# A change to a kernel

A Trainium2 kernel in Tile. Each change is traced through the code before it is run; then its result is given, and at the end why.

## The inputs

From the reference program:

~~~python
D_MODEL = 1024
BATCH = 1
SEQ = 512
DEPTH = 1
DN_HEADS = 8
DN_HEAD_DIM = 128
DN_DIM = DN_HEADS * DN_HEAD_DIM
DN_CHUNK = 64
CONV_WIDTH = 4
SGU_GROUPS = 8
SGU_GROUP_DIM = 128
SGU_DIM = SGU_GROUPS * SGU_GROUP_DIM
SGU_CHUNK = 128
N_GROUPS = 4
EXPERTS_PER_GROUP = 4
N_EXPERTS = N_GROUPS * EXPERTS_PER_GROUP
TOP_K_IN_GROUP = 2
EXPERT_FF = 256
DEEPNORM_ALPHA = (2.0 * DEPTH) ** 0.25
DEEPNORM_BETA = (8.0 * DEPTH) ** -0.25
LN_EPS = 1e-5
NORM_EPS = 1e-6
PROJ_SIZES = (3 * DN_DIM, DN_DIM, DN_HEADS, DN_HEADS, 2 * SGU_DIM, D_MODEL, D_MODEL)
PROJ_DIM = sum(PROJ_SIZES)
kernel_name = "hybrid_deltanet_sgu_hmoe_deepnorm"
_drawn_inputs = setup_inputs
def setup_inputs(seed: int = 0) -> dict:
    key = jax.random.key(seed)
    ks = jax.random.split(key, 24)
    f32 = jnp.float32
    nrm = lambda k, shape, scale: jax.random.normal(k, shape, f32) * scale
    dt = jnp.exp(jax.random.uniform(ks[4], (DEPTH, DN_HEADS), f32,
                                    minval=float(np.log(1e-3)), maxval=float(np.log(1e-1))))
    return {
        "x": nrm(ks[0], (BATCH, SEQ, D_MODEL), 1.0),
        "w_in": nrm(ks[1], (DEPTH, D_MODEL, PROJ_DIM), D_MODEL ** -0.5),
        "conv_w": nrm(ks[2], (DEPTH, CONV_WIDTH, 3 * DN_DIM), CONV_WIDTH ** -0.5),
        "a_log": jnp.log(jax.random.uniform(ks[3], (DEPTH, DN_HEADS), f32, minval=1.0, maxval=16.0)),
        "dt_bias": dt + jnp.log(-jnp.expm1(-dt)),
        "dn_norm_g": 1.0 + nrm(ks[5], (DEPTH, DN_HEAD_DIM), 0.1),
        "w_dn_out": nrm(ks[6], (DEPTH, DN_DIM, D_MODEL), DN_DIM ** -0.5),
        "sgu_ln_g": 1.0 + nrm(ks[7], (DEPTH, SGU_DIM), 0.1),
        "sgu_ln_b": nrm(ks[8], (DEPTH, SGU_DIM), 0.02),
        "spatial_w": nrm(ks[9], (DEPTH, SGU_GROUPS, SGU_CHUNK, SGU_CHUNK), 0.05),
        "spatial_b": 1.0 + nrm(ks[10], (DEPTH, SGU_GROUPS, SGU_CHUNK), 0.1),
        "w_sgu_out": nrm(ks[11], (DEPTH, SGU_DIM, D_MODEL), SGU_DIM ** -0.5),
        "w_out": nrm(ks[12], (DEPTH, D_MODEL, D_MODEL), D_MODEL ** -0.5 * DEEPNORM_BETA),
        "ln1_g": 1.0 + nrm(ks[13], (DEPTH, D_MODEL), 0.1),
        "ln1_b": nrm(ks[14], (DEPTH, D_MODEL), 0.02),
        "router_group_w": nrm(ks[15], (DEPTH, D_MODEL, N_GROUPS), D_MODEL ** -0.5),
        "router_group_b": nrm(ks[16], (DEPTH, N_GROUPS), 0.01),
        "router_expert_w": nrm(ks[17], (DEPTH, D_MODEL, N_EXPERTS), D_MODEL ** -0.5),
        "router_expert_b": nrm(ks[18], (DEPTH, N_EXPERTS), 0.01),
        "expert_w_gate": nrm(ks[19], (DEPTH, N_EXPERTS, D_MODEL, EXPERT_FF), D_MODEL ** -0.5),
        "expert_w_up": nrm(ks[20], (DEPTH, N_EXPERTS, D_MODEL, EXPERT_FF), D_MODEL ** -0.5),
        "expert_w_down": nrm(ks[21], (DEPTH, N_EXPERTS, EXPERT_FF, D_MODEL), EXPERT_FF ** -0.5 * DEEPNORM_BETA),
        "ln2_g": 1.0 + nrm(ks[22], (DEPTH, D_MODEL), 0.1),
        "ln2_b": nrm(ks[23], (DEPTH, D_MODEL), 0.02),
    }
def setup_inputs(seed=0):
    import zlib
    import numpy as np
    out = dict(_drawn_inputs(seed))
    spreads = {}
    factors = {'dn_norm_g': 2.798,
     'sgu_ln_g': 5.025,
     'sgu_ln_b': 45.889,
     'spatial_b': 2.847,
     'router_group_b': 26.886,
     'router_expert_b': 29.559,
     'ln2_b': 2.925}
    for name, (base, spread) in spreads.items():
        noise = np.random.default_rng([zlib.crc32(name.encode()), seed]).standard_normal(out[name].shape)
        drawn = base * np.exp(spread * noise) if base else spread * noise
        out[name] = __import__('jax').numpy.asarray(drawn.astype(out[name].dtype))
    for name, factor in factors.items():
        out[name] = (out[name] * factor).astype(out[name].dtype)
    return out
~~~

## The kernel

This version passes the check below. Parts that the changes do not touch are left out, as marked.

~~~python
import math
from contextlib import ExitStack
import numpy as np
import concourse.bass as bass
import concourse.tile as tile
from concourse import mybir
from concourse._compat import with_exitstack
F32 = mybir.dt.float32
F32R = mybir.dt.float32r
F16 = mybir.dt.float16
BF16 = mybir.dt.bfloat16
I32 = mybir.dt.int32
# ... lines 13 to 15 left out
D = 1024
S = 512
NT = 4
H = 8
KT = 8
NE = 16
FF = 256
ALPHA = 2.0 ** 0.25
LN_EPS = 1e-5
NORM_EPS = 1e-6
NEG = -1e30
CAP = 128
NBLK = S // CAP
COLS = {"q": 0, "k": 1024, "v": 2048, "z": 3072, "ab": 4096, "u": 4112, "vs": 5136, "gdn": 6160, "gsgu": 7184}
@with_exitstack
def body(ctx: ExitStack, tc: tile.TileContext, P: dict, out, dbg=None):
    nc = tc.nc
    dbg = dbg or {}
    V, A, G, T, SP = nc.vector, nc.scalar, nc.gpsimd, nc.tensor, nc.sync
    psA = ctx.enter_context(tc.tile_pool(name="psA", bufs=4, space=bass.MemoryType.PSUM))
    psB = ctx.enter_context(tc.tile_pool(name="psB", bufs=4, space=bass.MemoryType.PSUM))
    dram = ctx.enter_context(tc.tile_pool(name="dram", bufs=1, space=bass.MemoryType.DRAM))
# ... lines 38 to 40 left out
    first = nc.sbuf_base
# ... lines 42 to 52 left out
    def reg(kb, *shape, dt=F32):
        n = int(np.prod(shape))
        o = int(round(kb * 256))
        assert o + n <= n_all, (kb, shape)
        return shaped(place(o, n, dt), shape)
# ... lines 58 to 62 left out
    def pa():
        t = psA.tile([128, 512], F32, name="pa")
        return t
    def pb():
        t = psB.tile([128, 512], F32, name="pb")
        return t
    def v3(ap, b=128):
        return ap.rearrange("p (a b) -> p a b", b=b)
# ... lines 71 to 77 left out
    def cst(*shape, dt=F32, parts=128):
        ap, coff[0] = carve(coff[0], shape, dt, parts)
        return ap
    def temps(kb, limit_kb):
        o = [int(kb * 256)]
        def get(*shape, dt=F32, parts=128):
            ap, o[0] = carve(o[0], shape, dt, parts)
            assert o[0] <= limit_kb * 256, (kb, o)
            return ap
        return get
    et = temps(168, 184)
    jp = et(128, dt=I32)
    G.iota(jp, pattern=[[1, 128]], base=0, channel_multiplier=-1)
    ident = cst(128)
    V.tensor_scalar(ident, jp, 0.0, None, op0=ALU.is_equal)
    def bcast(src_ap, n):
        return bass.AP(tensor=src_ap.tensor, offset=src_ap.offset, ap=[[0, 128], [1, n]])
    def brow(al, src_ap, n):
        t = al(n)
        SP.dma_start(t, bcast(src_ap, n))
        return t
    XR = reg(104, NT, D)
    XHI = regr(0, KT, S)
    XLO = regr(16, KT, S)
    x_in = P["x"][0].rearrange("(i p) d -> p i d", p=128)
    for hh in range(2):
        for i in range(NT):
            SP.dma_start(XR[:, i, hh * 512:hh * 512 + 512], x_in[:, i, hh * 512:hh * 512 + 512])
    w_in = P["w_in"][0]
    K = tc.keep_in_program_order
# ... lines 108 to 110 left out
    def split(raw, lo, hi, eng=V, pin=lambda ins: ins):
        pin(A.activation(hi, raw, AF.Copy))
        pin(eng.tensor_tensor(lo, raw, f_(hi), ALU.subtract))
    def wfetch(src):
        i = wcnt[0]
        wcnt[0] += 1
        raw, lo = both(WRAW[i % 3], KT, 256)
        SP.dma_start(raw, src.rearrange("(k p) n -> p k n", p=128))
        return raw, lo, i
    def wload(src, eng=V, fetched=None):
        raw, lo, i = fetched or wfetch(src)
        hi = regr(WHI[i % 2], KT, 256)
        if fetched is None:
            split(raw, lo, hi, eng)
        else:
            for n in range(2):
                ks = slice(n * KT // 2, (n + 1) * KT // 2)
                split(raw[:, ks], lo[:, ks], hi[:, ks], eng, K)
        return hi, lo
    def wcol(name, cch):
        return w_in[:, COLS[name] + cch * 256:COLS[name] + (cch + 1) * 256]
    wab, wabl = both(183, KT, 16)
    wabh = et(KT, 16, dt=F32R)
    SP.dma_start(wab, w_in[:, COLS["ab"]:COLS["ab"] + 16].rearrange("(k p) n -> p k n", p=128))
    w_k0 = wfetch(wcol("k", 0))
    alog = brow(et, P["a_log"][0], 8)
    dtb = brow(et, P["dt_bias"][0], 8)
    rows = et(128)
    for o, nm in ((0, "conv_w"), (96, "sgu_ln_g"), (104, "sgu_ln_b"), (112, "ln1_g"), (120, "ln1_b")):
        v = P[nm][0]
        v = v.rearrange("j (n c) -> (j n) c", c=128) if nm == "conv_w" else v.rearrange("(n c) -> n c", c=128)
        SP.dma_start(rows[o:o + v.shape[0]], v)
    mixer_only = coff[0]
    ng_b = brow(cst, P["dn_norm_g"][0], 128)
    upper = et(128)
    V.tensor_scalar(upper, jp, 0.0, None, op0=ALU.is_ge)
    ones = cst(128)
    V.memset(ones, 1.0)
    def warm(n):
        p = pb()
        for _ in range(n):
            K(T.matmul(p[:, 0:128], ones, ones, start=True, stop=True))
    warm(8)
    for k in range(KT):
        p = pa()
        for i in range(NT):
            T.transpose(p[:, i * 128:(i + 1) * 128], XR[:, i, k * 128:(k + 1) * 128], ident)
# ... lines 158 to 167 stand in the diff
        for k in range(KT):
            mm3(p, whi[:, k, j * 128:(j + 1) * 128], wlo[:, k, j * 128:(j + 1) * 128],
                XHI[:, k, :] if rh is None else rh(k), XLO[:, k, :] if rl is None else rl(k),
                k == 0, k == KT - 1)
        return p
    def tok_tile(w, i, lh=None, ll=None):
        whi, wlo = w
        p = pa()
        ts = slice(i * 128, (i + 1) * 128)
        for k in range(KT):
            mm3(p[:, :256], (XHI if lh is None else lh)[:, k, ts], (XLO if ll is None else ll)[:, k, ts],
                whi[:, k, :], wlo[:, k, :], k == 0, k == KT - 1)
        return p[:, :256]
    HC = (H, NT)
    split(wab, wabl, wabh, V, K)
    w_k0 = wload(None, V, w_k0)
    p = pa()
    for k in range(KT):
        mm3(p[:16], wabh[:, k, :], wabl[:, k, :], XHI[:, k, :], XLO[:, k, :], k == 0, k == KT - 1)
    p2 = pb()
    T.transpose(p2[:, :128], rows, ident)
    A.activation(colT, p2[:, :128], AF.Copy)
    abT = et(S, parts=16)
    A.activation(abT, p[:16], AF.Copy)
    p = pb()
    pab = p[:, :64].rearrange("p (c a) -> p a c", a=16)
    for i in range(NT):
        T.transpose(p[:, i * 16:(i + 1) * 16], abT[:, i * 128:(i + 1) * 128], ident[:16, :16])
    B8 = lambda ap: ap[:, :, None].to_broadcast([128, H, NT])
    magic = cst(1, dt=I32)
    G.iota(magic, pattern=[[0, 1]], base=0x5f3759df, channel_multiplier=0)
    early = [coff[0]]
    beta = cst(*HC)
    A.activation(beta, pab[:, 8:16], AF.Sigmoid)
    sx, se, su, sl = (et(*HC) for _ in range(4))
    V.tensor_tensor(sx, pab[:, 0:8], B8(dtb), ALU.add)
    A.activation(se, sx, AF.Abs)
    A.activation(se, se, AF.Exp, scale=-1.0)
    V.tensor_scalar(su, se, 1.0, None, op0=ALU.add)
# ... lines 207 to 209 left out
    V.tensor_scalar(su, su, 1.0, None, op0=ALU.subtract)
    V.tensor_tensor(su, se, su, ALU.subtract)
    V.tensor_tensor(sl, sl, su, ALU.add)
    V.scalar_tensor_tensor(sl, sx, 0.0, sl, op0=ALU.max, op1=ALU.add)
# ... lines 214 to 217 left out
    p = pb()
    T.matmul(p[:, 0:32], upper, gfl, start=True, stop=True)
    T.matmul(p[:, 32:64], ones, gfl, start=True, stop=True)
# ... lines 221 to 223 left out
    ngc, nG, Gc, GL, kd = (cst(*HC) for _ in range(5))
# ... lines 225 to 228 left out
    V.tensor_tensor(kd, gl, gc, ALU.subtract)
    A.activation(kd, kd, AF.Exp)
    p = pb()
    T.transpose(p[:32, :128], gc.rearrange("p a b -> p (a b)"), ident)
    gcT = et(128, parts=32)
    V.tensor_copy(gcT, p[:32, :128])
    gcd = dram.tile([32, 128], F32, name="gcd")
    SP.dma_start(gcd, gcT)
    QK = reg(136, NT, H, 128)
    DM = QK
    for c in range(NT):
        src = bass.AP(tensor=gcd.tensor, offset=gcd.offset + c * 128, ap=[[0, 128], [NT * 128, H], [1, 128]])
        SP.dma_start(DM[:, c], src)
        G.affine_select(out=DM[:, c], in_=DM[:, c], compare_op=ALU.is_ge, fill=NEG, base=0, pattern=[[0, 8], [1, 128]],
# ... lines 243 to 260 left out
        A.activation(acc, p, AF.Copy, scale=wc(3))
# ... lines 262 to 269 left out
    for cch in range(4):
# ... lines 271 to 329 left out
    V.tensor_scalar(rs, rs, 0.5, None, op0=ALU.mult)
    for cch in range(4):
# ... lines 332 to 346 left out
    for cch in range(4):
# ... lines 348 to 361 left out
        at, xm = AT[:, c, hs], XM[:, c, hs]
# ... lines 363 to 395 left out
        for hh in range(2):
# ... lines 397 to 434 left out
    for cch in range(4):
# ... lines 436 to 444 left out
        V.tensor_scalar(yi, ti, 1, None, op0=ALU.logical_shift_right)
# ... lines 446 to 462 left out
        for hh in range(2):
# ... lines 464 to 470 left out
    for cch in range(4):
# ... lines 472 to 476 left out
    for cch in range(4):
# ... lines 478 to 485 left out
    G.affine_select(out=WSR, in_=WSR, compare_op=ALU.is_ge, fill=0.0, base=0, pattern=[[0, 8], [-1, 128]],
                    channel_multiplier=1)
    for hh in range(2):
# ... lines 489 to 493 left out
    for hh in range(2):
# ... lines 495 to 500 left out
    st, mv = cst(NT, 4, 6), cst(NT, 2)
    lnt, rst, lna, nmr = (cst(NT) for _ in range(4))
    def ln_part(ap, i, n, parts):
        w = D // parts
        V.bn_stats(st[:, i, n], ap[:, n * w:(n + 1) * w])
# ... lines 506 to 537 left out
    YHI = regr(104, 8, S)
    YLO = regr(152, 8, S)
    SIG = [reg(184, S), reg(186, S)]
    YT = [reg(188, S), reg(190, S)]
    HT = reg(120, NT, D)
    for i in range(NT):
        SP.dma_start(HT[:, i, :], x_in[:, i, :])
    for cch in range(4):
# ... lines 546 to 550 left out
        w2 = wload(P["w_dn_out"][0][:, cols])
        for j in range(2):
            p = chan_tile(w2, j, lambda k: OHI[:, :, k], lambda k: OLO[:, :, k])
            V.tensor_tensor(YT[j], p, SIG[j], ALU.mult)
        w3 = wload(wcol("gsgu", cch))
        for j in range(2):
            p = chan_tile(w3, j)
            A.activation(SIG[j], p, AF.Sigmoid)
        w4 = wload(P["w_sgu_out"][0][:, cols])
        for j in range(2):
            n = cch * 2 + j
            p = chan_tile(w4, j, lambda k: GHI[:, k], lambda k: UG[k][1])
            V.tensor_tensor(SIG[j], p, SIG[j], ALU.mult)
            G.tensor_tensor(YT[j], YT[j], SIG[j], ALU.add)
            A.activation(YHI[:, n], YT[j], AF.Copy)
            V.tensor_tensor(YLO[:, n], YT[j], f_(YHI[:, n]), ALU.subtract)
    GR_RAW = [0, 8, 16, 24, 72, 80, 88, 96, 136, 144, 168, 176, 104, 112, 64]
    GR_HI = [56, 32, 40, 48]
    order = []
    for e in range(NE + 1):
        if e < NE:
# ... lines 572 to 575 left out
    def eload(n):
        if n >= len(order):
            return
        e, part = order[n]
        kb = GR_RAW[n % len(GR_RAW)]
        if part < 2:
            raw, lo = both(kb, 4, 512)
            ks = slice(part * 512, part * 512 + 512)
            SP.dma_start(raw[:, :, 0:FF], P["expert_w_gate"][0][e][ks].rearrange("(k p) f -> p k f", p=128))
            SP.dma_start(raw[:, :, FF:512], P["expert_w_up"][0][e][ks].rearrange("(k p) f -> p k f", p=128))
        else:
            raw, lo = both(kb, 2, D)
            SP.dma_start(raw, P["expert_w_down"][0][e].rearrange("(k p) d -> p k d", p=128))
        raws[order[n]] = raw, lo
    def esplit(n, eng=None):
        if n >= len(order):
            return
        e, part = order[n]
        raw, lo = raws[order[n]]
        kb = GR_HI[n % len(GR_HI)]
        hi = regr(kb, 4, 512) if part < 2 else regr(kb, 2, D)
        ready[order[n]] = hi, lo
        halves = (slice(0, 2), slice(2, 4)) if part < 2 else (slice(0, 1), slice(1, 2))
        for s in halves:
            K(A.activation(hi[:, s], raw[:, s], AF.Copy))
        def rest(eng):
            for s in halves:
                K(eng.tensor_tensor(lo[:, s], raw[:, s], f_(hi[:, s]), ALU.subtract))
        if eng == "later":
            return rest
        rest(eng or (V if part < 2 or e > 13 else G))
    LNR = reg(184, 2, D)
    def ln_rows(gname, bname, dst):
        SP.dma_start(dst[:, 0], bcast(P[gname][0], D))
        SP.dma_start(dst[:, 1], bcast(P[bname][0], D))
    ln_rows("ln1_g", "ln1_b", LNR)
    wr = reg(192, KT, 20)
    SP.dma_start(wr[:, :, 0:4], P["router_group_w"][0].rearrange("(k p) n -> p k n", p=128))
    SP.dma_start(wr[:, :, 4:20], P["router_expert_w"][0].rearrange("(k p) n -> p k n", p=128))
    late = temps(early[0] / 256, early[1] / 256)
    rb = late(20)
    SP.dma_start(rb[:, 0:4], bcast(P["router_group_b"][0], 4))
    SP.dma_start(rb[:, 4:20], bcast(P["router_expert_b"][0], 16))
    wrs = late(2, 20)
    wrg = cst(KT, 20)
    V.tensor_tensor(wrg, wr, colT[:, 120:128, None].to_broadcast([128, KT, 20]), ALU.mult)
    V.tensor_reduce(wrs[:, 1], wrg.rearrange("p k n -> p n k"), axis=AX.X, op=ALU.add)
    V.tensor_tensor(wrg, wr, colT[:, 112:120, None].to_broadcast([128, KT, 20]), ALU.mult)
    V.tensor_reduce(wrs[:, 0], wrg.rearrange("p k n -> p n k"), axis=AX.X, op=ALU.add)
    p = pb()
    T.matmul(p[:, 0:40], ones, wrs, start=True, stop=True)
    gsb = late(2, 20)
# ... lines 628 to 651 stand in the diff
    ones_b = late(128, dt=BF16)
    V.memset(ones_b, 1.0)
    iof, irb, pid = late(16), late(128, dt=BF16), late(1)
    G.iota(iof, pattern=[[1, 16]], base=0, channel_multiplier=0, allow_small_or_imprecise_dtypes=True)
    G.iota(irb, pattern=[[1, 128]], base=0, channel_multiplier=0, allow_small_or_imprecise_dtypes=True)
    G.iota(pid, pattern=[[0, 1]], base=0, channel_multiplier=1, allow_small_or_imprecise_dtypes=True)
    below, places = late(4, 4), late(2, 4)
    G.iota(below, pattern=[[1, 4], [-1, 4]], base=0, channel_multiplier=0, allow_small_or_imprecise_dtypes=True)
    V.tensor_scalar(below, below, 0.0, None, op0=ALU.is_gt)
    G.iota(places, pattern=[[1, 2], [1, 4]], base=-3, channel_multiplier=0, allow_small_or_imprecise_dtypes=True)
    eps1 = late(1)
    G.memset(eps1, LN_EPS)
# ... lines 664 to 673 stand in the diff
        A.activation(b, b, AF.Identity, scale=rst[:, i:i + 1], bias=nmr[:, i:i + 1])
# ... lines 675 to 694 stand in the diff
        V.tensor_reduce(ra, cmp, axis=AX.X, op=ALU.add)
        V.tensor_reduce(rb_, cmp.rearrange("p g j k -> p g k j"), axis=AX.X, op=ALU.add)
        V.tensor_tensor(ra, ra, rb_, ALU.subtract)
# ... lines 698 to 754 stand in the diff
            esplit(nxt[0])
            nxt[0] += 1
    NL = 12
    sli, idx, gsl = cst(NT, 2, dt=I32), cst(16, dt=I32), cst(16)
    rke = cst(NE - NL, NT)
    rkv = rke.rearrange("p e i -> p i e")
    def rank_tokens(dst, ro):
        p = pb()
        for i in range(NT):
            for n in range(2):
                for m in range(2):
                    T.matmul(p[:, 0:16], ro[:, i, n], TE[:, i, n, m], start=i + n + m == 0,
                             stop=i == NT - 1 and n + m == 2)
        V.tensor_copy(dst, p[:, 0:16])
    rank_tokens(idx, RO)
    p = pb()
    for i in range(NT):
        T.matmul(p[:, 0:16], ones_b, EA[:, i], start=i == 0, stop=i == NT - 1)
    cmx = rt(1)
    V.tensor_reduce(cmx, p[:, 0:16], axis=AX.X, op=ALU.max)
    cmi = cst(1, dt=I32)
    V.tensor_copy(cmi, cmx)
    XG = [reg(o, D) for o in (184, 188, 192, 160, 164)]
    def gather(e):
        if e < NE:
            return G.indirect_dma_start(out=XG[e % 5], out_offset=None, in_=hD,
                                        in_offset=bass.IndirectOffsetOnAxis(ap=idx[:, e:e + 1], axis=0))
# ... lines 782 to 787 stand in the diff
    V.tensor_tensor(ge, lg[:, :, 0:4], gm[:, :, None].to_broadcast([128, NT, 4]), ALU.subtract)
    A.activation(ge, ge, AF.Exp)
    V.tensor_reduce(pg, ge, axis=AX.X, op=ALU.add)
    V.tensor_scalar(pg, pg, ALPHA, None, op0=ALU.mult)
    ml, e2, t1, eid, s32 = rt(NT, 2), rt(NT), rt(NT), cst(NT, 2), rt(NT, 2, 16)
    V.tensor_tensor(s32, EO, lg[:, :, None, 4:20].to_broadcast([128, NT, 2, 16]), ALU.mult)
    V.tensor_reduce(ml, s32, axis=AX.X, op=ALU.add)
    V.tensor_tensor(e2, ml[:, :, 1], ml[:, :, 0], ALU.subtract)
    A.activation(e2, e2, AF.Exp)
    V.scalar_tensor_tensor(t1, e2, 1.0, pg, op0=ALU.add, op1=ALU.mult)
    V.reciprocal(gt[:, :, 0], t1)
# ... lines 799 to 885 stand in the diff
    V.scalar_tensor_tensor(slf, eid, float(CAP), rk2, op0=ALU.mult, op1=ALU.add)
    V.scalar_tensor_tensor(slf, ovr, float(ZROW), slf, op0=ALU.mult, op1=ALU.add)
    V.tensor_scalar(sli, slf, float(ZROW), None, op0=ALU.min)
    rs4 = cst(NT, NE - NL, 2)
    V.tensor_tensor(rs4.rearrange("p i e n -> p i n e"), EO[:, :, :, NL:NE],
                    rk2[:, :, :, None].to_broadcast([128, NT, 2, NE - NL]), ALU.mult)
    V.tensor_reduce(rkv, rs4, axis=AX.X, op=ALU.add)
    V.scalar_tensor_tensor(rkv, EA[:, :, NL:NE], -1.0, rkv, op0=ALU.add, op1=ALU.add)
    XGH, XGL = regr(152, KT, 128), regr(156, KT, 128)
    SGB, FHH = cst(FF), cst(2, 128, dt=F32R)
    FHL = carve(mixer_only, (2, 128), F32R)[0]
    yD = dram.tile([ZROW + 1, D], F32, name="yD")
    Y_LAST = [(regr(o, D), regr(o + 4, D)) for o in (136, 144, 168, 176)]
    OHT = [regr(o, S) for o in (188, 190, 192, 194)]
    def turn(e, hh):
        if e >= NE:
            return
        p = pb()
        for u in range(4):
            k = hh * 4 + u
            K(T.transpose(p[:, u * 128:(u + 1) * 128], XG[e % 5][:, k * 128:(k + 1) * 128], ident))
        hs = slice(hh * 4, hh * 4 + 4)
        K(A.activation(XGH[:, hs], v3(p), AF.Copy))
        K(V.tensor_tensor(XGL[:, hs], v3(p), f_(XGH[:, hs]), ALU.subtract))
    pgu = {}
    used = [0]
    def kmm3(*args):
        K(T.matmul(args[0], args[1], args[3], start=args[5], stop=False))
        K(T.matmul(args[0], args[1], args[4], start=False, stop=False))
        K(T.matmul(args[0], args[2], args[3], start=False, stop=args[6]))
    def gate_up(e, part):
        if e >= NE:
            return
        if part == 0:
            pgu[e] = pa()
        wh, wl = ready[(e, part)]
        for k in range(4):
            kk = part * 4 + k
            kmm3(pgu[e], XGH[:, kk], XGL[:, kk], wh[:, k], wl[:, k], kk == 0, kk == KT - 1)
        used[0] += 1
        eload(used[0] - 1 + len(GR_RAW))
    def down(e, n):
        wh, wl = ready[(e, 2)]
        p = pa()
        ns = slice(n * 512, (n + 1) * 512)
        for f in range(2):
            kmm3(p, FHH[:, f], FHL[:, f], wh[:, f, ns], wl[:, f, ns], f == 0, f == 1)
        if n == 1:
            used[0] += 1
            eload(used[0] - 1 + len(GR_RAW))
        w_ = gsl[:, e:e + 1]
        yo = XG[(e + 2) % 5]
        if e >= NL:
            yh, yl = Y_LAST[e - NL]
            K(A.activation(yh[:, ns], p, AF.Copy, scale=w_))
            K(V.scalar_tensor_tensor(yl[:, ns], p, w_, f_(yh[:, ns]), op0=ALU.mult, op1=ALU.subtract))
        elif n == 0:
            K(V.tensor_scalar(yo[:, ns], p, w_, None, op0=ALU.mult))
        else:
            K(A.activation(yo[:, ns], p, AF.Copy, scale=w_))
            SP.dma_start(yD[e * CAP:(e + 1) * CAP], yo)
    def swiglu(e):
        if e < NE:
            K(A.activation(SGB, pgu[e][:, 0:FF], AF.Silu))
            K(V.tensor_tensor(SGB, SGB, pgu[e][:, FF:512], ALU.mult))
    acc = {}
    def rows_of_last(i, n, ms, pool=pb):
        if ms[0] == 0:
            acc[i, n] = pool()
        for m in ms:
            for y in Y_LAST[m]:
                K(T.matmul(acc[i, n], OHT[m][:, i * 128:(i + 1) * 128], y[:, n * 512:(n + 1) * 512],
                           start=m == 0 and y is Y_LAST[m][0], stop=m == NE - NL - 1 and y is Y_LAST[m][1]))
    EPS2 = LN_EPS / ALPHA ** 2
    eps2 = cst(1)
    G.memset(eps2, EPS2)
# ... lines 962 to 974 stand in the diff
    turn(1, 1)
    swiglu(0)
    splits()
    rkD = dram.tile([(NE - NL) * NT, 128], F32, name="rkD")
    p = pb()
    T.transpose(p[:(NE - NL) * NT, :128], rke.rearrange("p e i -> p (e i)"), ident)
    rkT = cst(128, parts=(NE - NL) * NT)
    A.activation(rkT, p[:(NE - NL) * NT, :128], AF.Copy)
    SP.dma_start(rkD, rkT)
    for e in range(NE):
        gate_up(e + 1, 0)
        if e < NE - 2:
            splits()
        p = pb()
        for f in range(2):
            K(T.transpose(p[:, f * 128:(f + 1) * 128], SGB[:, f * 128:(f + 1) * 128], ident))
        K(A.activation(FHH, v3(p[:, 0:256]), AF.Copy))
        K(V.tensor_tensor(FHL, v3(p[:, 0:256]), f_(FHH), ALU.subtract))
        turn(e + 2, 0)
        if e == NE - 1:
            rows_of_last(1, 0, (0, 1))
        gate_up(e + 1, 1)
        splits()
        turn(e + 2, 1)
        gather(e + 5)
        if e == NL - 2:
            OHR = reg(24, NE - NL, NT, 128)
            SP.dma_start(OHR, bass.AP(tensor=rkD.tensor, offset=rkD.offset,
                                      ap=[[0, 128], [NT * 128, NE - NL], [128, NT], [1, 128]]))
        swiglu(e + 1)
        splits()
        down(e, 0)
        down(e, 1)
        if e == NE - 2:
            rows_of_last(0, 0, (0, 1))
            rows_of_last(0, 1, (0, 1))
        if e == NL:
            YG = [[reg(o + 4 * n, D) for n in range(2)] for o in (72, 80, 88, 96)]
            for i in range(NT):
                for n in range(2):
                    K(G.indirect_dma_start(out=YG[i][n], out_offset=None, in_=yD,
                                           in_offset=bass.IndirectOffsetOnAxis(ap=sli[:, i, n:n + 1], axis=0)))
            for i in range(NT):
                for n in range(2):
                    K(G.tensor_tensor(HT[:, i], HT[:, i], YG[i][n], ALU.add))
        if e == NL:
            for m in range(NE - NL):
                K(V.tensor_scalar(OHT[m], OHR[:, m].rearrange("p i t -> p (i t)"), pid, None, op0=ALU.is_equal))
        if e == NE - 3:
            LNR2 = reg(160, 2, D)
            ln_rows("ln2_g", "ln2_b", LNR2)
    out_v = out.rearrange("b (i p) d -> p (b i) d", p=128)
    lsm, lnm, lss, lsd = cst(NT, 2), cst(NT), cst(NT), cst(NT)
    K(A.activation(lsd[:, 0:1], eps2, AF.Sqrt))
    JUNK = reg(32, NT, D)
    def total(i):
        for n in range(2):
            h_ = HT[:, i, n * 512:(n + 1) * 512]
            K(V.scalar_tensor_tensor(h_, acc[i, n], 1.0, h_, op0=ALU.mult, op1=ALU.add, accum_out=lsm[:, i, n:n + 1]))
        K(V.tensor_scalar(lnm[:, i:i + 1], lsm[:, i, 0:1], lsm[:, i, 1:2], -1.0 / D, op0=ALU.add, op1=ALU.mult))
        K(A.activation(JUNK[:, i], HT[:, i], AF.Square, bias=lnm[:, i:i + 1], accum_out=lss[:, i:i + 1]))
        K(A.activation(lsd[:, i:i + 1], lss[:, i:i + 1], AF.Sqrt, scale=1.0 / D, bias=eps2))
    def inv_std(i):
        c = slice(i, i + 1)
        K(V.tensor_scalar(lnt[:, c], lss[:, c], -0.5 / D, -0.5 * EPS2, op0=ALU.mult, op1=ALU.add))
        K(V.reciprocal(rst[:, c], lsd[:, c]))
        K(V.tensor_scalar(lna[:, c], rst[:, c], rst[:, c], lnt[:, c], op0=ALU.mult, op1=ALU.mult))
        K(V.tensor_scalar(rst[:, c], lna[:, c], 1.5, rst[:, c], op0=ALU.add, op1=ALU.mult))
        K(V.tensor_tensor(nmr[:, c], lnm[:, c], rst[:, c], ALU.mult))
    def half1(i, w):
        a = HT[:, i, 0:w]
        K(V.scalar_tensor_tensor(a, a, lnm[:, i:i + 1], LNR2[:, 0, 0:w], op0=ALU.add, op1=ALU.mult))
    def half2(i, w):
        a, b = HT[:, i, 0:w], HT[:, i, w:D]
        K(A.activation(b, b, AF.Identity, scale=rst[:, i:i + 1], bias=nmr[:, i:i + 1]))
        K(V.scalar_tensor_tensor(a, a, rst[:, i:i + 1], LNR2[:, 1, 0:w], op0=ALU.mult, op1=ALU.add))
        K(G.tensor_tensor(b, b, LNR2[:, 0, w:D], ALU.mult))
# ... lines 1052 to 1091 left out
~~~

## The check

Each version is built for the chip and then run in the instruction-level simulator with its race detector on. The run must end, and the outputs must be finite and agree with the reference within bounds. A version can fail by a data race, a semaphore race, a deadlock, NaN or inf, wrong values, a read of memory that it has not written, or a refusal by the build. The simulator fills memory that was never written with NaN and refuses most reads of bytes that still belong to an earlier tile. Tile gives a tile its slot at its first write; tiles of one tag take their slots in the order in which the code first writes them, while other ready work may be reordered; a deadlock over slots is found when the kernel is built. The race detector takes semaphore waits and drains, with what follows from them, as order. Queue order serves between TensorE's matmuls and transposes, except in the row-tile case below; on another engine it does not order a compute instruction's write after an earlier compute instruction's read, whatever the distance. It also counts as data races, when nothing orders them, two engines on one PSUM bank and 32-partition quadrant, reads included; two matmuls from different row tiles of one tiling mode into one bank and quadrant; and two Pool instructions in which different Q7 cores both read or both write the same 16 partitions, the cores being counted from each operand's start partition. A wait on an engine's compute instruction covers its earlier compute instructions. Most reads of SBUF or PSUM bytes last written under another tensor's name are refused, padding included.

## Change 1, to the kernel above

~~~diff
--- before.py
+++ after.py
@@ -158,10 +158,10 @@
         K(A.activation(XHI[:, k, :], p, AF.Copy))
         K(V.tensor_tensor(XLO[:, k, :], p, f_(XHI[:, k, :]), ALU.subtract))
     colT = cst(128)
-    def mm3(o, lh, ll, rh, rl, first, last):
-        T.matmul(o, lh, rh, start=first, stop=False)
-        T.matmul(o, lh, rl, start=False, stop=False)
-        T.matmul(o, ll, rh, start=False, stop=last)
+    def mm3(o, lh, ll, rh, rl, first, last, pin=lambda ins: ins):
+        pin(T.matmul(o, lh, rh, start=first, stop=False))
+        pin(T.matmul(o, lh, rl, start=False, stop=False))
+        pin(T.matmul(o, ll, rh, start=False, stop=last))
     def chan_tile(w, j, rh=None, rl=None):
         whi, wlo = w
         p = pa()
@@ -628,24 +628,33 @@
     V.tensor_copy(gsb[:, 0], p[:, 0:20])
     V.tensor_tensor(gsb[:, 1], p[:, 20:40], rb, ALU.add)
     wo = P["w_out"][0]
-    def out_tile(w, cch, i):
-        p = tok_tile(w, i, YHI, YLO)
-        hc = HT[:, i, cch * 256:(cch + 1) * 256]
-        V.scalar_tensor_tensor(hc, hc, ALPHA, p, op0=ALU.mult, op1=ALU.add)
-        ln_part(HT[:, i], i, cch, 4)
-    for cch in (0, 1):
-        w = wload(wo[:, cch * 256:(cch + 1) * 256])
-        for i in range(NT):
-            out_tile(w, cch, i)
-    w2 = wload(wo[:, 512:768])
-    w3 = wload(wo[:, 768:1024])
+    wq, po = {}, {}
+    def out_half(cch, i, hh):
+        whi, wlo = wq[cch]
+        if hh == 0:
+            po[cch, i] = pa()
+        p = po[cch, i][:, 0:256]
+        ts = slice(i * 128, (i + 1) * 128)
+        for k in range(hh * 4, hh * 4 + 4):
+            mm3(p, YHI[:, k, ts], YLO[:, k, ts], whi[:, k], wlo[:, k], k == 0, k == KT - 1, K)
+        if hh == 1:
+            hc = HT[:, i, cch * 256:(cch + 1) * 256]
+            V.scalar_tensor_tensor(hc, hc, ALPHA, p, op0=ALU.mult, op1=ALU.add)
+            ln_part(HT[:, i], i, cch, 4)
+    for cch in range(4):
+        wq[cch] = wload(wo[:, cch * 256:(cch + 1) * 256])
+        if cch < 2:
+            for i in range(NT):
+                for hh in range(2):
+                    out_half(cch, i, hh)
     for n in range(12):
         eload(n)
     hD = dram.tile([S, D], F32, name="hD")
     lg = late(NT, 20)
     lgT = late(128, parts=20)
     lgb = late(20)
-    jp2 = late(128, dt=I32)
+    rt = temps(48, 54)
+    jp2 = rt(128, dt=I32)
     G.iota(jp2, pattern=[[1, 128]], base=0, channel_multiplier=-1)
     upper_s = late(128, dt=BF16)
     V.tensor_scalar(upper_s, jp2, 0.0, None, op0=ALU.is_gt)
@@ -664,10 +673,9 @@
     lns = late(NT)
     A.activation(lns[:, 0:1], eps1, AF.Sqrt)
     PT = [reg(192 + n, 2, 128) for n in range(4)]
-    rt = temps(48, 54)
     RO = reg(54, NT, 2, 128, dt=BF16)
     EO, EA, rk2 = cst(NT, 2, 16), cst(NT, 16, dt=BF16), cst(NT, 2)
-    TE = rt(NT, 2, 2, 16, dt=BF16)
+    TE = late(NT, 2, 2, 16, dt=BF16)
     cmp, ra, rb_, oh2, s16 = rt(5, 4, 4), rt(5, 4), rt(5, 4), rt(2, 5, 4), rt(16)
     def normalize(i, w):
         a, b = HT[:, i, 0:w], HT[:, i, w:D]
@@ -675,20 +683,49 @@
         G.tensor_tensor(b, b, LNR[:, 0, w:D], ALU.mult)
         G.tensor_tensor(b, b, LNR[:, 1, w:D], ALU.add)
         V.scalar_tensor_tensor(a, a, rst[:, i:i + 1], LNR[:, 1, 0:w], op0=ALU.mult, op1=ALU.add)
-    def logits_part(i, cch, plg):
+    ptc, plg, ptl = [0], {}, {}
+    def transposes(i, cch):
         p = pb()
         for u in range(2):
             k = cch * 2 + u
-            T.transpose(p[:, u * 128:(u + 1) * 128], HT[:, i, k * 128:(k + 1) * 128], ident)
-        A.activation(PT[cch], v3(p[:, 0:256]), AF.Copy)
+            K(T.transpose(p[:, u * 128:(u + 1) * 128], HT[:, i, k * 128:(k + 1) * 128], ident))
+        ptl[i, cch] = PT[ptc[0] % 4]
+        ptc[0] += 1
+        A.activation(ptl[i, cch], v3(p[:, 0:256]), AF.Copy)
+    def logits_part(i, cch):
+        if cch == 0:
+            plg[i] = pa()
         for u in range(2):
             k = cch * 2 + u
-            T.matmul(plg[:20, :128], wrg[:, k, :], PT[cch][:, u], start=k == 0, stop=k == KT - 1)
+            K(T.matmul(plg[i][:20, :128], wrg[:, k, :], ptl[i, cch][:, u], start=k == 0, stop=k == KT - 1))
+        if cch == 3:
+            A.activation(lgT, plg[i][:20, :128], AF.Copy)
     def rank_one_hot(ro, rk, i):
         for n in range(2):
             V.tensor_scalar(ro[:, i, n], irb, rk[:, i, n:n + 1], None, op0=ALU.is_equal)
-    def route(i):
-        lj = lg[:, i].rearrange("p (g j) -> p g j", j=4)
+    def finish(i):
+        w = 384 if i < NT - 1 else 704
+        plt = pb()
+        K(T.transpose(plt[:, :20], lgT, ident[:20, :20]))
+        c = slice(i, i + 1)
+        V.bn_aggr(mv[:, i], st[:, i, 0:4])
+        A.activation(lns[:, c], mv[:, i, 1:2], AF.Sqrt, bias=eps1)
+        V.tensor_scalar(lnt[:, c], mv[:, i, 1:2], -0.5, -0.5 * LN_EPS, op0=ALU.mult, op1=ALU.add)
+        a, b = HT[:, i, 0:w], HT[:, i, w:D]
+        V.scalar_tensor_tensor(a, a, mv[:, i, 0:1], LNR[:, 0, 0:w], op0=ALU.subtract, op1=ALU.mult)
+        V.reciprocal(rst[:, c], lns[:, c])
+        V.tensor_scalar(lna[:, c], rst[:, c], rst[:, c], lnt[:, c], op0=ALU.mult, op1=ALU.mult)
+        V.tensor_scalar(rst[:, c], lna[:, c], 1.5, rst[:, c], op0=ALU.add, op1=ALU.mult)
+        V.scalar_tensor_tensor(nmr[:, c], mv[:, i, 0:1], -1.0, rst[:, c], op0=ALU.mult, op1=ALU.mult)
+        A.activation(b, b, AF.Identity, scale=rst[:, i:i + 1], bias=nmr[:, i:i + 1])
+        G.tensor_tensor(b, b, LNR[:, 0, w:D], ALU.mult)
+        G.tensor_tensor(b, b, LNR[:, 1, w:D], ALU.add)
+        V.scalar_tensor_tensor(a, a, rst[:, i:i + 1], LNR[:, 1, 0:w], op0=ALU.mult, op1=ALU.add)
+        stored[i] = SP.dma_start(hD[i * 128:(i + 1) * 128], HT[:, i])
+        V.scalar_tensor_tensor(lgb, gsb[:, 0], nmr[:, i:i + 1], gsb[:, 1], op0=ALU.mult, op1=ALU.add)
+        V.scalar_tensor_tensor(lg[:, i], plt[:, :20], rst[:, i:i + 1], lgb, op0=ALU.mult, op1=ALU.add)
+        gj = lambda ap: ap.rearrange("p (g j) -> p g j", j=4)
+        lj = gj(lg[:, i])
         full = [128, 5, 4, 4]
         V.tensor_tensor(cmp, lj[:, :, None, :].to_broadcast(full), lj[:, :, :, None].to_broadcast(full), ALU.is_ge)
         V.tensor_tensor(cmp, cmp, below[:, None].to_broadcast(full), ALU.mult)
@@ -698,57 +735,31 @@
         V.tensor_tensor(oh2, ra[:, None].to_broadcast([128, 2, 5, 4]),
                         places[:, :, None].to_broadcast([128, 2, 5, 4]), ALU.is_le)
         goh = oh2[:, 0, 0, :, None].to_broadcast([128, 4, 4])
-        gj = lambda ap: ap.rearrange("p (g j) -> p g j", j=4)
         V.tensor_tensor(gj(EA[:, i]), oh2[:, 1, 1:5], goh, ALU.mult)
         V.tensor_tensor(gj(EO[:, i, 0]), oh2[:, 0, 1:5], goh, ALU.mult)
         V.tensor_tensor(EO[:, i, 1], EA[:, i], EO[:, i, 0], ALU.subtract)
+    def ranks(i):
         p = pb()
         for m in range(i + 1):
-            T.matmul(p[:, 0:16], upper_s if m == i else ones_b, EA[:, m], start=m == 0, stop=m == i)
+            K(T.matmul(p[:, 0:16], upper_s if m == i else ones_b, EA[:, m], start=m == 0, stop=m == i))
         for n in range(2):
             V.scalar_tensor_tensor(s16, EO[:, i, n], 1.0, p[:, 0:16], op0=ALU.mult, op1=ALU.mult,
                                    accum_out=rk2[:, i, n:n + 1])
+        rank_one_hot(RO, rk2, i)
         V.tensor_scalar(TE[:, i, :, 0], EO[:, i], float(128 * i), None, op0=ALU.mult)
         V.tensor_scalar(TE[:, i, :, 1], EO[:, i], pid, None, op0=ALU.mult)
-        rank_one_hot(RO, rk2, i)
-    def finish(i, plg):
-        w = 640
-        A.activation(lgT, plg[:20, :128], AF.Copy)
-        p = pb()
-        T.transpose(p[:, :20], lgT, ident[:20, :20])
-        c = slice(i, i + 1)
-        V.bn_aggr(mv[:, i], st[:, i, 0:4])
-        A.activation(lns[:, c], mv[:, i, 1:2], AF.Sqrt, bias=eps1)
-        V.tensor_scalar(lnt[:, c], mv[:, i, 1:2], -0.5, -0.5 * LN_EPS, op0=ALU.mult, op1=ALU.add)
-        a = HT[:, i, 0:w]
-        V.scalar_tensor_tensor(a, a, mv[:, i, 0:1], LNR[:, 0, 0:w], op0=ALU.subtract, op1=ALU.mult)
-        V.reciprocal(rst[:, c], lns[:, c])
-        V.tensor_scalar(lna[:, c], rst[:, c], rst[:, c], lnt[:, c], op0=ALU.mult, op1=ALU.mult)
-        V.tensor_scalar(rst[:, c], lna[:, c], 1.5, rst[:, c], op0=ALU.add, op1=ALU.mult)
-        V.scalar_tensor_tensor(nmr[:, c], mv[:, i, 0:1], -1.0, rst[:, c], op0=ALU.mult, op1=ALU.mult)
-        normalize(i, w)
-        SP.dma_start(hD[i * 128:(i + 1) * 128], HT[:, i])
-        V.scalar_tensor_tensor(lgb, gsb[:, 0], nmr[:, i:i + 1], gsb[:, 1], op0=ALU.mult, op1=ALU.add)
-        V.scalar_tensor_tensor(lg[:, i], p[:, :20], rst[:, i:i + 1], lgb, op0=ALU.mult, op1=ALU.add)
-        route(i)
-    later = []
-    for i in (0, 1):
-        out_tile(w2, 2, i)
-    for i in range(NT):
-        if i == 2:
-            out_tile(w2, 2, 2)
-            out_tile(w2, 2, 3)
-        if i == 3:
-            esplit(0, V)
-        plg = pb()
-        for cch in range(3):
-            logits_part(i, cch, plg)
-        out_tile(w3, 3, i)
-        logits_part(i, 3, plg)
-        finish(i, plg)
-    for n in range(12, len(GR_RAW)):
-        eload(n)
-    later = esplit(1, "later")
+    stored = {}
+    for step in """c20a c20b c21a t00 c21b l00 t01 c22a l01 t02 c22b l02 t10 c30a l10 t11 c30b l11 t12 c31a t03 l12
+                   c31b l03 t20 c32a f0 t13 l20 t21 c32b l13 l21 t22 c23a f1 t23 l22 r0 c23b l23 t30 c33a f2 l30 t31
+                   r1 c33b l31 t32 l32 t33 r2 l33 f3 r3""".split():
+        kind, v = step[0], [int(x) for x in step[1:3] if x.isdigit()]
+        if kind == "c":
+            out_half(v[0], v[1], int(step[3] == "b"))
+        else:
+            {"t": transposes, "l": logits_part, "f": finish, "r": ranks}[kind](*v)
+    eload(12)
+    with tc.issue_after(stored[NT - 1].ins):
+        eload(13)
     nxt = [2]
     def splits(n=1):
         for _ in range(n):
@@ -782,6 +793,8 @@
     gather(0)
     second = gather(1)
     warm(8)
+    esplit(0, V)
+    later = esplit(1, "later")
     gt = cst(NT, 2)
     ge, pg, gm = rt(NT, 4), rt(NT), rt(NT)
     V.tensor_reduce(gm, lg[:, :, 0:4], axis=AX.X, op=ALU.max)
@@ -799,87 +812,12 @@
     V.tensor_tensor(gt[:, :, 1], gt[:, :, 0], e2, ALU.mult)
     V.tensor_tensor(s32, EO, iof[:, None, None, :].to_broadcast([128, NT, 2, 16]), ALU.mult)
     V.tensor_reduce(eid, s32, axis=AX.X, op=ALU.add)
-    yO = dram.tile([(NBLK - 1) * NE * CAP, D], F32, name="yO")
-    iD = dram.tile([NE * (NBLK - 1), CAP, 1], I32, name="iD")
-    with tc.issue_after(second.ins):
-        most = nc.values_load(cmi[0:1, 0:1], min_val=0, max_val=S,
-                              skip_runtime_bounds_check_because="a count of tokens")
-    gto = cst(NT, 2)
-    with tc.If(most > CAP):
-        OW, OX, OXT, OY = reg(40, 2048), reg(160, D), reg(164, KT, 128), reg(160, D)
-        OS, OFT = reg(164, FF), reg(165, FF)
-        ORO = reg(164, NT, 2, 128, dt=BF16)
-        oidx, ork, oi = cst(NBLK - 1, 16, dt=I32), cst(NT, 2), cst(1, dt=I32)
-        V.tensor_scalar(gto, rk2, float(CAP), None, op0=ALU.is_ge)
-        V.tensor_tensor(gto, gt, gto, ALU.mult)
-        for b in range(1, NBLK):
-            V.tensor_scalar(ork, rk2, float(CAP * b), None, op0=ALU.subtract)
-            for i in range(NT):
-                rank_one_hot(ORO, ork, i)
-            rank_tokens(oidx[:, b - 1], ORO)
-            SP.dma_start(iD.rearrange("(e b) p o -> p b (e o)", b=NBLK - 1)[:, b - 1], oidx[:, b - 1])
-        with tc.For_i(0, NE, 1) as eo:
-            wex = lambda nm, r: P[nm][0][bass.ds(eo, 1)].rearrange("o (k p) f -> p (o k) f", p=128)[:, r]
-            for b in range(1, NBLK):
-                SP.dma_start(oi, iD[bass.ds(eo * (NBLK - 1) + (b - 1), 1)].rearrange("b p o -> p (b o)"))
-                G.indirect_dma_start(out=OX, out_offset=None, in_=hD,
-                                     in_offset=bass.IndirectOffsetOnAxis(ap=oi[:, 0:1], axis=0))
-                for hh in range(2):
-                    p = pb()
-                    for u in range(4):
-                        k = hh * 4 + u
-                        T.transpose(p[:, u * 128:(u + 1) * 128], OX[:, k * 128:(k + 1) * 128], ident)
-                    V.tensor_copy(OXT[:, hh * 4:hh * 4 + 4], v3(p))
-                p = pa()
-                OGU = OW.rearrange("p (k f) -> p k f", f=512)
-                for hh in range(2):
-                    ks = slice(hh * 4, hh * 4 + 4)
-                    SP.dma_start(OGU[:, :, 0:FF], wex("expert_w_gate", ks))
-                    SP.dma_start(OGU[:, :, FF:512], wex("expert_w_up", ks))
-                    for k in range(4):
-                        T.matmul(p, OXT[:, hh * 4 + k], OGU[:, k], start=hh + k == 0, stop=hh * 4 + k == KT - 1)
-                A.activation(OS, p[:, 0:FF], AF.Silu)
-                V.tensor_tensor(OS, OS, p[:, FF:512], ALU.mult)
-                p = pb()
-                for f in range(2):
-                    T.transpose(p[:, f * 128:(f + 1) * 128], OS[:, f * 128:(f + 1) * 128], ident)
-                V.tensor_copy(OFT, p[:, 0:256])
-                OD = OW.rearrange("p (k d) -> p k d", d=D)
-                SP.dma_start(OD, wex("expert_w_down", slice(0, 2)))
-                for n in range(2):
-                    p = pa()
-                    ns = slice(n * 512, (n + 1) * 512)
-                    for f in range(2):
-                        T.matmul(p, OFT[:, f * 128:(f + 1) * 128], OD[:, f, ns], start=f == 0, stop=f == 1)
-                    V.tensor_copy(OY[:, ns], p)
-                SP.dma_start(yO[bass.ds(eo * ((NBLK - 1) * CAP) + (b - 1) * CAP, CAP)], OY)
-        osl, oslf = cst(NT, 2, dt=I32), cst(NT, 2)
-        V.tensor_scalar(oslf, rk2, float(-CAP), 0.0, op0=ALU.add, op1=ALU.max)
-        V.scalar_tensor_tensor(oslf, eid, float((NBLK - 1) * CAP), oslf, op0=ALU.mult, op1=ALU.add)
-        V.tensor_copy(osl, oslf)
-        for i in range(NT):
-            for n in range(2):
-                G.indirect_dma_start(out=OX, out_offset=None, in_=yO,
-                                     in_offset=bass.IndirectOffsetOnAxis(ap=osl[:, i, n:n + 1], axis=0))
-                V.scalar_tensor_tensor(HT[:, i], OX, gto[:, i, n:n + 1], HT[:, i], op0=ALU.mult, op1=ALU.add)
-    A.activation(gto[:, 0, 0:1], ones[:, 0:1], AF.Copy)
-    warm(3)
-    later2 = esplit(2, "later")
-    nxt[0] = 3
     GE, GB = cst(NT, 2, 16), cst(NT, 2, 3, 16, dt=BF16)
     V.tensor_tensor(GE, EO, gt[:, :, :, None].to_broadcast([128, NT, 2, 16]), ALU.mult)
     for n in range(3):
         V.tensor_copy(GB[:, :, :, n], GE)
         if n < 2:
             V.tensor_tensor(GE, GE, GB[:, :, :, n], ALU.subtract)
-    p = pb()
-    for i in range(NT):
-        for n in range(2):
-            T.matmul(p[:, 0:48], RO[:, i, n], GB[:, i, n].rearrange("p a b -> p (a b)"),
-                     start=i + n == 0, stop=i == NT - 1 and n == 1)
-    V.tensor_copy(gsl, p[:, 0:16])
-    V.tensor_tensor(gsl, gsl, p[:, 16:32], ALU.add)
-    V.tensor_tensor(gsl, gsl, p[:, 32:48], ALU.add)
     ZROW = NL * CAP
     slf, ovr = cst(NT, 2), cst(NT, 2)
     V.tensor_scalar(ovr, rk2, float(CAP), None, op0=ALU.is_ge)
@@ -962,13 +900,86 @@
     G.memset(SGB[0:1], 0.0)
     for n in range(4):
         SP.dma_start(yD[ZROW:ZROW + 1, n * 256:(n + 1) * 256], SGB[0:1])
-    for e in range(2, 5):
-        gather(e)
+    gather(2)
     turn(0, 0)
     turn(0, 1)
     later(V)
-    later2(V)
+    yO = dram.tile([(NBLK - 1) * NE * CAP, D], F32, name="yO")
+    iD = dram.tile([NE * (NBLK - 1), CAP, 1], I32, name="iD")
+    most = nc.values_load(cmi[0:1, 0:1], min_val=0, max_val=S,
+                          skip_runtime_bounds_check_because="a count of tokens")
+    gto = cst(NT, 2)
+    with tc.If(most > CAP):
+        OW, OX, OXT, OY = reg(40, 2048), reg(160, D), reg(164, KT, 128), reg(160, D)
+        OS, OFT = reg(164, FF), reg(165, FF)
+        ORO = reg(164, NT, 2, 128, dt=BF16)
+        oidx, ork, oi = cst(NBLK - 1, 16, dt=I32), cst(NT, 2), cst(1, dt=I32)
+        V.tensor_scalar(gto, rk2, float(CAP), None, op0=ALU.is_ge)
+        V.tensor_tensor(gto, gt, gto, ALU.mult)
+        for b in range(1, NBLK):
+            V.tensor_scalar(ork, rk2, float(CAP * b), None, op0=ALU.subtract)
+            for i in range(NT):
+                rank_one_hot(ORO, ork, i)
+            rank_tokens(oidx[:, b - 1], ORO)
+            SP.dma_start(iD.rearrange("(e b) p o -> p b (e o)", b=NBLK - 1)[:, b - 1], oidx[:, b - 1])
+        with tc.For_i(0, NE, 1) as eo:
+            wex = lambda nm, r: P[nm][0][bass.ds(eo, 1)].rearrange("o (k p) f -> p (o k) f", p=128)[:, r]
+            for b in range(1, NBLK):
+                SP.dma_start(oi, iD[bass.ds(eo * (NBLK - 1) + (b - 1), 1)].rearrange("b p o -> p (b o)"))
+                G.indirect_dma_start(out=OX, out_offset=None, in_=hD,
+                                     in_offset=bass.IndirectOffsetOnAxis(ap=oi[:, 0:1], axis=0))
+                for hh in range(2):
+                    p = pb()
+                    for u in range(4):
+                        k = hh * 4 + u
+                        T.transpose(p[:, u * 128:(u + 1) * 128], OX[:, k * 128:(k + 1) * 128], ident)
+                    V.tensor_copy(OXT[:, hh * 4:hh * 4 + 4], v3(p))
+                p = pa()
+                OGU = OW.rearrange("p (k f) -> p k f", f=512)
+                for hh in range(2):
+                    ks = slice(hh * 4, hh * 4 + 4)
+                    SP.dma_start(OGU[:, :, 0:FF], wex("expert_w_gate", ks))
+                    SP.dma_start(OGU[:, :, FF:512], wex("expert_w_up", ks))
+                    for k in range(4):
+                        T.matmul(p, OXT[:, hh * 4 + k], OGU[:, k], start=hh + k == 0, stop=hh * 4 + k == KT - 1)
+                A.activation(OS, p[:, 0:FF], AF.Silu)
+                V.tensor_tensor(OS, OS, p[:, FF:512], ALU.mult)
+                p = pb()
+                for f in range(2):
+                    T.transpose(p[:, f * 128:(f + 1) * 128], OS[:, f * 128:(f + 1) * 128], ident)
+                V.tensor_copy(OFT, p[:, 0:256])
+                OD = OW.rearrange("p (k d) -> p k d", d=D)
+                SP.dma_start(OD, wex("expert_w_down", slice(0, 2)))
+                for n in range(2):
+                    p = pa()
+                    ns = slice(n * 512, (n + 1) * 512)
+                    for f in range(2):
+                        T.matmul(p, OFT[:, f * 128:(f + 1) * 128], OD[:, f, ns], start=f == 0, stop=f == 1)
+                    V.tensor_copy(OY[:, ns], p)
+                SP.dma_start(yO[bass.ds(eo * ((NBLK - 1) * CAP) + (b - 1) * CAP, CAP)], OY)
+        osl, oslf = cst(NT, 2, dt=I32), cst(NT, 2)
+        V.tensor_scalar(oslf, rk2, float(-CAP), 0.0, op0=ALU.add, op1=ALU.max)
+        V.scalar_tensor_tensor(oslf, eid, float((NBLK - 1) * CAP), oslf, op0=ALU.mult, op1=ALU.add)
+        V.tensor_copy(osl, oslf)
+        for i in range(NT):
+            for n in range(2):
+                G.indirect_dma_start(out=OX, out_offset=None, in_=yO,
+                                     in_offset=bass.IndirectOffsetOnAxis(ap=osl[:, i, n:n + 1], axis=0))
+                V.scalar_tensor_tensor(HT[:, i], OX, gto[:, i, n:n + 1], HT[:, i], op0=ALU.mult, op1=ALU.add)
+    A.activation(gto[:, 0, 0:1], ones[:, 0:1], AF.Silu)
+    for e in range(3, 5):
+        gather(e)
+    splits()
     gate_up(0, 0)
+    p = pb()
+    for i in range(NT):
+        for n in range(2):
+            T.matmul(p[:, 0:48], RO[:, i, n], GB[:, i, n].rearrange("p a b -> p (a b)"),
+                     start=i + n == 0, stop=i == NT - 1 and n == 1)
+    V.tensor_copy(gsl, p[:, 0:16])
+    V.tensor_tensor(gsl, gsl, p[:, 16:32], ALU.add)
+    V.tensor_tensor(gsl, gsl, p[:, 32:48], ALU.add)
+    eload(14)
     turn(1, 0)
     splits()
     gate_up(0, 1)
~~~

### Trace

1. The hunks in order.
- H1: `mm3` gains `pin`, with identity as default.
- H2: `out_tile` becomes `out_half` (tag `pa`, `po`, `wq`). All four `wload` calls move into one loop. `rt = temps(48, 54)` moves up, and `jp2` moves from `late` to `rt`.
- H3: `TE` moves from `rt` to `late`.
- H4: `transposes` (tag `pb`, ring `PT[ptc % 4]`) is split from `logits_part`. `plg` moves from `pb` to `pa`. The `lgT` copy moves into `logits_part(i, 3)`. `finish` inlines `normalize` and the first half of `route`, with `w` 384 or 704.
- H5: `ranks(i)` and a step string are added. `eload(13)` is issued after the last `hD` store. `eload(14)`, `esplit(0)` and `esplit(1)` leave this place.
- H6: `esplit(0, V)` and `esplit(1, "later")` come after `warm(8)`.
- H7: the `If` block, `warm(3)`, `esplit(2, "later")`, `nxt[0] = 3` and the `gsl` matmul are removed.
- H8: the `If` returns after `turn(0, 1)`, then gathers 3 and 4, `splits()`, the `gsl` matmul and `eload(14)`.

2. H1 and H2, weights. `hi` is `WHI[i % 2]`, `lo` lies in `WRAW[i % 3]`. Inside the loop, `wq[0]` is fully read (`i` 0..3, both halves) before `wload` for cch 2 rewrites its `hi`; `wq[1]` likewise before cch 3. `wq[3]` takes the raw slot of cch 0, already consumed. No `wload` follows, so `wq[2]` and `wq[3]` stay intact through the string. `start` is `k == 0` (half a) and `stop` is `k == KT - 1` (half b), on a private `pa` tile.

3. Is the string complete? c2x: c20, c21, c22, c23, each a before b. c3x: c30, c31, c32, c33, each a before b. t and l cover 00..03, 10..13, 20..23, 30..33; f0..f3 and r0..r3 appear once. Parsing: "c20a"[1:3] gives [2, 0] and [3] gives "a"; "f0"[1:3] gives [0].

4. Does a transpose read `HT` before its column block is updated? t02 follows c20b, t12 follows c21b, t03 follows c30b, t13 follows c31b, t22 follows c22b, t23 follows c32b, t32 follows c23b, t33 follows c33b. Does it read after `finish` normalizes in place? f0 follows t03, f1 follows t13, f2 follows t23, f3 follows t33. `bn_aggr` over `st[:, i, 0:4]` comes after c3ib for each i.

5. The `PT` ring. Transpose order: t00, t01, t02, t10, t11, t12, t03, t20, t13, t21, t22, t23, t30, t31, t32, t33, slots 0,1,2,3 repeating. t11 reuses slot 0 after l00; t12 slot 1 after l01; t03 slot 2 after l02; t20 slot 3 after l10; t13 slot 0 after l11; t21 slot 1 after l12; t22 slot 2 after l03; t23 slot 3 after l20; t30 slot 0 after l13; t31 slot 1 after l21; t32 slot 2 after l22; t33 slot 3 after l23. Every reader precedes the overwrite.

6. `lgT` is one buffer. Writes: l03, l13, l23, l33. Reads: f0 (between l03 and l13), f1 (between l13 and l23), f2 (between l23 and l33), f3. Accumulation order per `plg[i]` is k = 0..7, with `start` at li0.

7. Tag `pa`, 4 slots, with TensorE pinned by `K`. Can a fifth tile be needed while four wait on later TensorE work?
- c21a: po20 (released by VectorE after c20b), po21. l00 adds plg0. c22a: plg0, po22.
- l10: plg0, plg1. c30a: plg0, plg1, po30. c31a: plg0, plg1, po31, with po30 draining: 4.
- After l03, plg0 is released by the `lgT` copy. c32a: plg1, po32. l20: plg1, po32, plg2, the fourth slot held by po31 or plg0, both finished on TensorE.
- c23a: plg2, po23. c33a: po33. l30: po33, plg3.
At most three tiles wait on later TensorE work, and the releasing ScalarE and VectorE instructions depend only on earlier steps. No cycle forms.

8. Tag `pb`. A transpose tile is freed by its ScalarE copy. `plt` lives until the `lg[:, i]` write inside the same `finish`, which needs no later TensorE instruction. `ranks(i)` reads `EA[:, 0..i]` and `EO[:, i]`, written in f0..fi; r0 follows f1, r1 follows f2, r2 follows f2, r3 follows f3. Each VectorE instruction there has at most one PSUM input, the limit in the Trainium skill, "PSUM — Partial Sum Buffer".

9. Space. `TE` is 4·2·2·16 bf16 = 512 bytes, `jp2` is 128 int32 = 512 bytes; the swap leaves both totals equal. `jp2` now lies at 48 KiB and is written by `G.iota` before `upper_s` reads it. The earlier occupants of 48 KiB and the values of `WHI` and `WRAW` are in lines left out; the printed first 12 loads use 0..32, 72..104, 136..152 and 168..184, none at 48. `GR_HI[3]` = 48 is rewritten by `esplit(3)`, after `upper_s` and the `s32` uses in program order.

10. Moved splits. `nxt = [2]` now stands. `esplit(0)` writes 56..64 and `esplit(1)` writes 32..40, reading `raws` 0 and 1 from `eload(0..11)`. `later(V)` precedes the `If`. `splits()` after the `If` performs `esplit(2)` into 40..48, where `OW` lies; the `If` has ended, and `nxt` reaches 3 at `gate_up(0, 0)` as before. If item 2 is a down part, its `lo` is now written on GpSimd, all SBUF operands, starting at partition 0. The body of `order` is left out.

11. `eload(14)` writes 64..72 and now follows `gate_up(0, 0)`, which calls `eload(0 + 15)` into `GR_RAW[0]`. The two targets differ. `raws` for item 14 is needed only when `nxt` reaches 14, three trips into the loop. `eload(12)` and `eload(13)` at 104 and 112 overwrite `YHI` after c33b, its last reader.

12. The moved `If`. It uses 40..48 and 160..168. `XG[3]` = 160 and `XG[4]` = 164 are gathered after it. `XG[0..2]` at 184..196, `XGH` and `XGL` at 152..160, and `RO` at 54..56 lie outside. It reads `gt`, `eid`, `rk2`, `TE`, `cmi`, all written earlier. `TE` in `late` is written in r0..r3. No PSUM tile is open across it: `turn` tiles are consumed, and `pgu[0]` is taken afterwards. The block adds into `HT` after `hD` was stored, and the gathers read `hD`, so their move changes no value.

13. Removed order. `tc.issue_after(second.ins)` was a NoSync edge, not a wait; `cmi` remains a data dependency of `values_load`. `Silu` of `ones` writes a finite value to `gto[:, 0, 0:1]`, which no printed line reads later. `gsl` is written before `down(0, 0)`; `RO` is read before 48..56 is rewritten: the `splits()` after `turn(1, 0)` is `esplit(3)`, and the `gsl` matmul precedes it. `gather(2)` writes 192..196 over `PT` after l33.

14. Weighing. No fault follows from the printed lines. The riskiest new access is the read of `RO` at 54..56 by the moved `gsl` matmul, closed by its place before the `splits()` that follows `turn(1, 0)`. Next is `pa` pressure under pinning, closed by step 7. The remaining doubt is the unprinted layout at 48 KiB. The forecast is a pass.

Verdict before the run: it passes the check (chance of passing: 77 in 100).

### Result

The version passed the check.

## Why change 1 passed

A near version deadlocked:

~~~text
DeadlockException: Deadlock detected!
Tile pa_5599 (needed by I-5474, BassTileConditionalBlock from kernel.py::922) is waiting for a slot of tag 'pa' (without tag= or offset=, a tile's tag is its name) of pool 'psA' (bufs=4); only 1 of that tag's slots is held (by pa_5435), but this control-flow block can't start until as many are free as its body uses.
If the tiles on a line above must be live at the same time, raise bufs= for their tag or give some of them another tag.
  line 1100, in kernel: with tile.TileContext(nc) as tc:
~~~

From that version to this one:

~~~diff
--- before.py
+++ after.py
@@ -905,18 +905,8 @@
     turn(0, 1)
     later(V)
-    gate_up(0, 0)
-    p = pb()
-    for i in range(NT):
-        for n in range(2):
-            T.matmul(p[:, 0:48], RO[:, i, n], GB[:, i, n].rearrange("p a b -> p (a b)"),
-                     start=i + n == 0, stop=i == NT - 1 and n == 1)
-    V.tensor_copy(gsl, p[:, 0:16])
-    V.tensor_tensor(gsl, gsl, p[:, 16:32], ALU.add)
-    V.tensor_tensor(gsl, gsl, p[:, 32:48], ALU.add)
     yO = dram.tile([(NBLK - 1) * NE * CAP, D], F32, name="yO")
     iD = dram.tile([NE * (NBLK - 1), CAP, 1], I32, name="iD")
-    with tc.issue_after(second.ins):
-        most = nc.values_load(cmi[0:1, 0:1], min_val=0, max_val=S,
-                              skip_runtime_bounds_check_because="a count of tokens")
+    most = nc.values_load(cmi[0:1, 0:1], min_val=0, max_val=S,
+                          skip_runtime_bounds_check_because="a count of tokens")
     gto = cst(NT, 2)
     with tc.If(most > CAP):
@@ -981,4 +971,13 @@
         gather(e)
     splits()
+    gate_up(0, 0)
+    p = pb()
+    for i in range(NT):
+        for n in range(2):
+            T.matmul(p[:, 0:48], RO[:, i, n], GB[:, i, n].rearrange("p a b -> p (a b)"),
+                     start=i + n == 0, stop=i == NT - 1 and n == 1)
+    V.tensor_copy(gsl, p[:, 0:16])
+    V.tensor_tensor(gsl, gsl, p[:, 16:32], ALU.add)
+    V.tensor_tensor(gsl, gsl, p[:, 32:48], ALU.add)
     eload(14)
     turn(1, 0)
~~~

The easiest place to break was the new position of `with tc.If(most > CAP):`. Its body takes tiles of tag `pa`: one `p = pa()` for the gate and up product and two for the down product, in a `for b in range(1, NBLK)` loop of three trips. The rule comes from the message: the block cannot start until as many slots of the tag are free as its body uses.

In the near version `gate_up(0, 0)` stood before the block. It executes `pgu[e] = pa()` and opens an accumulation that `gate_up(0, 1)` closes and `swiglu(0)` reads, both after the block. That tile is likely the held `pa_5435`, and `pa_5599` is likely one of the body's tiles; the message names no variable. With one of `bufs=4` slots held, the block waited for a release that only instructions behind it could give.

In this version `gate_up(0, 0)` follows the block and `splits()`. The last `pa` tiles before the block, `po[3, 3]` and `plg[3]`, are released at steps c33b and l33. The `pb` tiles of `turn(0, 0)` and `turn(0, 1)` are consumed inside `turn`. No printed line holds a `pa` or `pb` slot across the block. Behaviour on a chip: not run.

The trace in hindsight. Step 12 decided it: "No PSUM tile is open across it … `pgu[0]` is taken afterwards", the line the near version broke. Step 14 ranked the `RO` read and `pa` pressure in the string above it.

Step 12's "`RO` at 54..56", repeated in step 14, rests on `place`, which is left out: `reg` asserts only `o + n <= n_all`, with `n` = 4·2·128 = 1024 elements and 256 units per KiB, which alone would allow 54..58. At 2 bytes an element `RO` takes 2 KiB, and the pass agrees: `esplit(0, V)` writes from 56 before the moved `gsl` matmul reads `RO`. Either extent lies outside 40..48 and 160..168.

Step 7 has one order wrong: "l10: plg0, plg1. c30a: plg0, plg1, po30". In the string c30a comes before l10, so c30a holds plg0 and po30, and l10 adds plg1. Its count of at most three stands.

Steps 9 and 10 rested on left-out lines (layout at 48 KiB, `order`). The pass settles those doubts for the check.

To carry over. When a `tc.If` block is moved, list every pool tile first written before it and last read after it, for each tag the body also uses: one open accumulator of that tag was enough to deadlock the build here.
